# A change to a kernel

A Trainium2 kernel in Tile for eight cores. Each change is traced through the code before it is run; then its result is given, and at the end why.

## The inputs

From the reference program:

~~~python
D_MODEL = 1024
BATCH = 1
SEQ = 256
DEPTH = 2
N_A_LAYERS = DEPTH // 2
N_B_LAYERS = DEPTH - N_A_LAYERS
EPS = 1e-6
D_RNN = D_MODEL
RG_HEADS = 4
RG_BLOCK = D_RNN // RG_HEADS
CONV_W = 4
RG_C = 8.0
HEAD_DIM = 128
N_HEADS = D_MODEL // HEAD_DIM
D_ATT = N_HEADS * HEAD_DIM
MOBA_BLOCK = 256
MOBA_TOPK = 3
Q_CHUNK = 16
NEG_INF = -1e30
kernel_name = 'hawk_moba_yoco_hybrid'
_drawn_inputs = setup_float32
def setup_float32(seed: int = 0) -> dict:
    key = jax.random.key(0)
    ks = jax.random.split(key, 24)
    f32 = jnp.float32
    def nrm(k, shape, scale):
        return scale * jax.random.normal(k, shape, f32)
    a0 = jax.random.uniform(ks[12], (N_A_LAYERS, D_RNN), f32, 0.9, 0.999)
    s0 = a0 ** (1.0 / RG_C)
    return {
        'x': nrm(ks[0], (BATCH, SEQ, D_MODEL), 1.0),
        'c': nrm(ks[1], (BATCH, D_MODEL), 1.0),
        'mod_w': nrm(ks[2], (DEPTH, D_MODEL, 3 * D_MODEL), 0.5 * D_MODEL ** -0.5),
        'mod_b': nrm(ks[3], (DEPTH, 3 * D_MODEL), 0.02),
        'norm_g': 1.0 + nrm(ks[4], (DEPTH, D_MODEL), 0.02),
        'rg_w_in': nrm(ks[5], (N_A_LAYERS, D_MODEL, 2 * D_RNN), D_MODEL ** -0.5),
        'rg_conv_w': nrm(ks[6], (N_A_LAYERS, CONV_W, D_RNN), CONV_W ** -0.5),
        'rg_conv_b': nrm(ks[7], (N_A_LAYERS, D_RNN), 0.01),
        'rg_w_a': nrm(ks[8], (N_A_LAYERS, RG_HEADS, RG_BLOCK, RG_BLOCK), RG_BLOCK ** -0.5),
        'rg_b_a': nrm(ks[9], (N_A_LAYERS, D_RNN), 0.01),
        'rg_w_x': nrm(ks[10], (N_A_LAYERS, RG_HEADS, RG_BLOCK, RG_BLOCK), RG_BLOCK ** -0.5),
        'rg_b_x': nrm(ks[11], (N_A_LAYERS, D_RNN), 0.01),
        'rg_lambda': jnp.log(s0) - jnp.log1p(-s0),
        'rg_w_out': nrm(ks[13], (N_A_LAYERS, D_RNN, D_MODEL), D_RNN ** -0.5),
        'kv_norm_g': 1.0 + nrm(ks[14], (D_MODEL,), 0.02),
        'kv_mod_w': nrm(ks[15], (D_MODEL, 2 * D_MODEL), 0.5 * D_MODEL ** -0.5),
        'kv_mod_b': nrm(ks[16], (2 * D_MODEL,), 0.02),
        'w_kv': nrm(ks[17], (D_MODEL, 2 * D_ATT), D_MODEL ** -0.5),
        'att_w_in': nrm(ks[18], (N_B_LAYERS, D_MODEL, 2 * D_ATT), D_MODEL ** -0.5),
        'att_w_out': nrm(ks[19], (N_B_LAYERS, D_ATT, D_MODEL), D_ATT ** -0.5),
        'final_norm_g': 1.0 + nrm(ks[20], (D_MODEL,), 0.02),
    }
def setup_float32(seed=0):
    import zlib
    import numpy as np
    out = dict(_drawn_inputs(seed))
    spreads = {}
    factors = {'norm_g': 8.0,
     'rg_conv_b': 7.406,
     'rg_b_a': 8.0,
     'rg_b_x': 8.0,
     'kv_norm_g': 8.0,
     'kv_mod_b': 8.0,
     'final_norm_g': 2.957}
    for name, (base, spread) in spreads.items():
        noise = np.random.default_rng([zlib.crc32(name.encode()), seed]).standard_normal(out[name].shape)
        drawn = base * np.exp(spread * noise) if base else spread * noise
        out[name] = jnp.asarray(drawn.astype(out[name].dtype))
    for name, factor in factors.items():
        out[name] = (out[name] * factor).astype(out[name].dtype)
    return out
def setup_inputs():
    return {k: jnp.asarray(v).astype(jnp.bfloat16) for k, v in setup_float32(0).items()}
~~~

## The kernel

This version passes the check below.

~~~python
import concourse.bass as bass
from concourse import mybir
AF = mybir.ActivationFunctionType
ALU = mybir.AluOpType
AX = mybir.AxisListType
BF = mybir.dt.bfloat16
F32 = mybir.dt.float32
F16 = mybir.dt.float16
ALL = ("core_a", "core_b", "hbm")
G8 = [list(range(8))]
EPS = 1e-6
YS = 1.0 / 16
SC = 128.0 ** -0.5
QS = 1.0 / 64
def input_shard_spec():
    return {
        "c": (None, ALL),
        "mod_w": (None, ALL, None),
        "kv_mod_w": (ALL, None),
        "rg_conv_w": (None, None, ("core_a", "core_b")),
        "rg_conv_b": (None, ("core_a", "core_b")),
        "rg_w_a": (None, ("core_a", "core_b"), None, "hbm"),
        "rg_w_x": (None, ("core_a", "core_b"), None, "hbm"),
        "rg_b_a": (None, ALL),
        "rg_b_x": (None, ALL),
        "rg_lambda": (None, ALL),
        "rg_w_out": (None, None, ALL),
    }
def kernel(tc, ins, outs):
    nc = tc.nc
    with tc.tile_pool(name="sb", bufs=1) as sb, tc.tile_pool(
        name="ps", bufs=1, space=bass.MemoryType.PSUM
    ) as ps, tc.manual_schedule():
        _body(tc, nc, sb, ps, ins, outs)
def _body(tc, nc, sb, ps, ins, outs):
    V, S, P, T, Q = nc.vector, nc.scalar, nc.gpsimd, nc.tensor, nc.sync
    def st(name, shape, dt=BF):
        return sb.tile(list(shape), dt, name=name)
    def pt(name, shape, bank, dt=F32):
        return ps.tile(list(shape), dt, name=name, tag=f"b{bank}")
    def after(ins_, dep):
        tc.add_manual_dep(
            ins_.ins, dep.ins.name,
            mybir.DependencyInfo(mybir.DependencyClass.Sync, mybir.DependencyReason.DATA),
            reason="pace the loads",
        )
        return ins_
    cT = st("cT", [128, 1])
    wm0 = st("wm0", [128, 2048])
    xs = st("xs", [128, 2, 1024])
    prm = st("prm", [48, 128])
    prg = st("prg", [16, 128])
    prc = st("prc", [16, 128])
    prk = st("prk", [32, 128])
    wu = st("wu", [128, 8, 256])
    wg = st("wg", [128, 8, 128])
    wa = st("wa", [128, 2, 128])
    wx = st("wx", [128, 2, 128])
    wmr = st("wmr", [128, 6144])
    wo = st("wo", [128, 8, 128])
    wk = st("wk", [128, 4, 8, 128])
    w2 = st("w2", [128, 8, 1024])
    fg = st("fg", [128, 256])
    m0a = st("m0a", [128, 8, 16], F32)
    mra = st("mra", [128, 8, 40], F32)
    mga = st("mga", [128, 8, 8], F32)
    ya = [st(f"ya{h}", [128, 8, 128], F16) for h in range(2)]
    xa = st("xa", [128, 8, 2, 128], F16)
    sa = st("sa", [8, 2, 128])
    xr = st("xr", [128, 8, 32], F16)
    oa = st("oa", [128, 8, 32], F16)
    fa = st("fa", [128, 8, 256])
    Q.dma_start(out=cT[:], in_=ins["c"].rearrange("a p -> p a"))
    Q.dma_start(out=wm0[:], in_=ins["mod_w"][0, :, 0:2048])
    xv = ins["x"][0].rearrange("(t p) d -> p t d", p=128)
    for t in range(2):
        Q.dma_start(out=xs[:, t, :], in_=xv[:, t, :])
    P.dma_start(out=prm[0:48, :], in_=ins["mod_b"].rearrange("l (m p) -> (l m) p", p=128))
    S.dma_start(out=prg[:], in_=ins["norm_g"].rearrange("l (m p) -> (l m) p", p=128))
    S.preload_act_table_set("natural_log_exp_and_others")
    wz = st("wz", [128, 512])
    V.memset(wz[:], 0.0)
    ones = st("ones", [128, 128])
    V.memset(ones[:], 1.0)
    epsc = st("epsc", [128, 1], F32)
    V.memset(epsc[:], EPS)
    us = st("us", [128, 2, 260], F16)
    V.memset(us[:, :, 0:3], 0.0)
    ident = st("ident", [128, 128])
    P.affine_select(
        out=ident[:], in_=ones[:], pattern=[[1, 128]], compare_op=ALU.is_equal,
        fill=0.0, base=0, channel_multiplier=-1,
    )
    rows = {}
    at = 0
    for name, ap in (
        ("conv_w", ins["rg_conv_w"][0].rearrange("j (h p) -> (j h) p", p=128)),
        ("conv_b", ins["rg_conv_b"].rearrange("a (h p) -> (a h) p", p=128)),
        ("lam", ins["rg_lambda"]),
        ("b_a", ins["rg_b_a"]),
        ("b_x", ins["rg_b_x"]),
    ):
        n = ap.shape[0]
        rows[name] = (at, at + n)
        P.dma_start(out=prc[at : at + n, :], in_=ap[:, :])
        at += n
    nprc = at
    mkq = st("mkq", [128, 128])
    P.affine_select(
        out=mkq[:], in_=wz[:, 0:128], pattern=[[-1, 128]], compare_op=ALU.is_ge,
        fill=-1e30, base=0, channel_multiplier=1,
    )
    misc = pt("misc", [128, 512], 4)
    def warm(n, cols=256):
        for _ in range(n):
            T.matmul(misc[:, 256 : 256 + cols], lhsT=wz[:, 0:128], rhs=wz[:, 0:cols], start=True, stop=True)
    pid = Q.partition_id()
    vpid = V.partition_id()
    w_in = ins["rg_w_in"][0].rearrange("(k p) c -> p k c", p=128)
    def load_u(k):
        return Q.dma_start(out=wu[:, k : k + 4, :], in_=w_in[:, k : k + 4, bass.ds((pid // 2) * 256, 256)])
    load_u(0)
    warm(17)
    ce = st("ce", [128, 1], F32)
    V.tensor_scalar(ce[:], cT[:], -80.0, None, ALU.max)
    S.activation(ce[:], ce[:], AF.Exp, scale=-1.0)
    id8 = st("id8", [48, 48])
    V.tensor_scalar(id8[:], ident[0:48, 0:48], 0.125, None, ALU.mult)
    V.tensor_scalar(ce[:], ce[:], 1.0, None, ALU.add)
    V.reciprocal(ce[:], ce[:])
    cs = st("cs", [128, 1], F16)
    V.tensor_tensor(cs[:], ce[:], cT[:], ALU.mult)
    pr = st("pr", [128, 16], F32)
    ng = st("ng", [128, 16], F32)
    def par(name, a=0, b=None):
        lo, hi = rows[name]
        return pr[:, lo + a : (hi if b is None else lo + b)]
    cc_cm = tc.collective(
        replica_groups=G8,
        shared_outs=[t[:] for t in (m0a, mra, mga, ya[0], ya[1], xa, sa, xr, oa, fa)],
        sems=12,
    )
    with cc_cm as cc:
        sems = list(cc.sems)
        def ag(dst, src, pat="R p f -> S p R f", **kw):
            sem = sems.pop(0)
            inc = cc.remote_dma_broadcast_einops(dst, src, remote_sem=sem, repeat=pat, **kw)
            cc.wait_inc(sem, inc, acquire=[dst])
        def a2a(dst, src):
            sem = sems.pop(0)
            inc = cc.remote_dma_broadcast_einops(
                dst[:], src.rearrange("p (S s) -> p S s", S=8), remote_sem=sem, rearrange="R p S s -> S p R s")
            cc.wait_inc(sem, inc, acquire=[dst[:]])
        ngp = pt("ngp", [128, 16], 5)
        T.matmul(ngp[:], lhsT=prg[:], rhs=ident[0:16, 0:16], start=True, stop=True)
        V.tensor_copy(ng[:], ngp[:])
        T.matmul(misc[:, 128:144], lhsT=prm[0:48, :], rhs=id8[:, 0:16], start=True, stop=False)
        for m in range(16):
            mv = T.matmul(misc[:, 128 + m : 129 + m], lhsT=wm0[:, 128 * m : 128 * m + 128], rhs=cs[:], start=False, stop=(m == 15))
        m0s = st("m0s", [128, 16], F32)
        V.tensor_copy(m0s[:, 0:8], misc[:, 128:136])
        V.scalar_tensor_tensor(m0s[:, 8:16], misc[:, 136:144], 0.125, ng[:, 0:8], ALU.add, ALU.mult)
        ag(m0a[:], m0s[:])
        after(load_u(4), mv)
        Q.dma_start(out=wg[:], in_=w_in[:, :, bass.ds(pid * 128 + 1024, 128)])
        Q.dma_start(out=wa[:], in_=ins["rg_w_a"][0, 0].rearrange("(h p) c -> p h c", p=128))
        Q.dma_start(out=wx[:], in_=ins["rg_w_x"][0, 0].rearrange("(h p) c -> p h c", p=128))
        Q.dma_start(out=wmr[:, 0:1024], in_=ins["mod_w"][0, :, 2048:3072])
        Q.dma_start(out=wmr[:, 1024:3072], in_=ins["mod_w"][1, :, 0:2048])
        Q.dma_start(out=prk[0:16, :], in_=ins["kv_mod_b"].rearrange("(m p) -> m p", p=128))
        Q.dma_start(out=prk[16:24, :], in_=ins["kv_norm_g"].rearrange("(m p) -> m p", p=128))
        Q.dma_start(out=wmr[:, 3072:5120], in_=ins["kv_mod_w"][:, :])
        Q.dma_start(out=wo[:], in_=ins["rg_w_out"][0].rearrange("(p k) c -> p k c", k=8))
        w_qg = ins["att_w_in"][0].rearrange("(k p) (t c) -> p k t c", p=128, t=2)
        w_kv = ins["w_kv"].rearrange("(k p) (t c) -> p k t c", p=128, t=2)
        def load_k(i):
            src, t = ((w_qg, 0), (w_kv, 0), (w_kv, 1), (w_qg, 1))[i]
            return Q.dma_start(out=wk[:, i, :, :], in_=src[:, :, t, bass.ds(pid * 128, 128)])
        load_k(0)
        load_k(1)
        ss = st("ss", [128, 3], F32)
        sqj = st("sqj", [128, 2, 1024])
        S.activation(sqj[:, 0, :], xs[:, 0, :], AF.Square, accum_out=ss[:, 0:1])
        V.scalar_tensor_tensor(sqj[:, 1, 0:512], xs[:, 1, 0:512], 1.0, xs[:, 1, 0:512], ALU.mult, ALU.mult, accum_out=ss[:, 1:2])
        S.activation(sqj[:, 1, 512:1024], xs[:, 1, 512:1024], AF.Square, accum_out=ss[:, 2:3])
        V.tensor_tensor(ss[:, 1:2], ss[:, 1:2], ss[:, 2:3], ALU.add)
        xT = []
        for b in range(4):
            xT.append(pt(f"xT{b}", [128, 2, 256], b))
        for t in range(2):
            for k in range(8):
                T.matmul(xT[k // 2][:, k % 2, 128 * t : 128 * t + 128], lhsT=xs[:, t, 128 * k : 128 * k + 128],
                         rhs=ident[:], start=True, stop=True)
        prp = pt("prp", [128, 16], 6)
        T.matmul(prp[:, 0:nprc], lhsT=prc[0:nprc, :], rhs=ident[0:nprc, 0:nprc], start=True, stop=True)
        warm(4)
        m0 = st("m0", [128, 16], F32)
        V.tensor_reduce(m0[:], m0a[:].rearrange("p r m -> p m r"), AX.X, ALU.add)
        mh = st("mh", [128, 8], F16)
        V.tensor_copy(mh[:], m0[:, 0:8])
        rs = st("rs", [128, 2], F32)
        dg = st("dg", [128, 2, 128], F16)
        hT = [st(f"hT{k}", [128, 256], F16) for k in range(8)]
        def scale_h(k, eng):
            src = xT[k // 2][:, k % 2, :]
            if eng is V:
                V.tensor_scalar(hT[k][:], src, m0[:, 8 + k : 9 + k], None, ALU.mult)
            else:
                S.activation(hT[k][:], src, AF.Copy, scale=m0[:, 8 + k : 9 + k])
        y_ = st("spy", [128, 2], F32)
        sp = st("sp", [128, 1], F32)
        dgc = st("dgc", [128, 8, 128])
        cw = st("cw", [128, 2], F32)
        rsb = st("rsb", [128, 256], F32)
        cb = st("cb", [128, 2], F32)
        hb = st("hb", [128, 2], F32)
        scale_h(0, V)
        S.activation(rs[:], ss[:, 0:2], AF.Ln, scale=1.0 / 1024, bias=epsc[:])
        scale_h(1, S)
        S.activation(rs[:], rs[:], AF.Exp, scale=-0.5)
        scale_h(2, V)
        scale_h(3, S)
        V.tensor_copy(pr[:, 0:nprc], prp[:, 0:nprc])
        for t in range(2):
            V.tensor_scalar(dg[:, t, :], ident[:], rs[:, t : t + 1], None, ALU.mult)
        V.tensor_scalar(y_[:, 0:1], par("lam"), -1.0, None, ALU.mult)
        scale_h(5, S)
        scale_h(4, V)
        V.tensor_tensor(sp[:], y_[:, 0:1], par("lam"), ALU.min)
        scale_h(7, S)
        scale_h(6, V)
        for i in (1, 3, 5, 7):
            V.tensor_scalar(dgc[:, i, :], ident[:], par("conv_w", i, i + 1), None, ALU.mult)
        for i in (0, 2, 4):
            P.tensor_scalar(dgc[:, i, :], ident[:], par("conv_w", i, i + 1), None, ALU.mult)
        V.tensor_scalar(dgc[:, 6, :], ident[:], par("conv_w", 6, 7), None, ALU.mult)
        V.tensor_reduce(cw[:], pr[:, 0:8].rearrange("p (j h) -> p h j", h=2), AX.X, ALU.add)
        V.tensor_scalar(hb[:], pr[:, rows["b_a"][0] : rows["b_x"][1]], 0.5, None, ALU.mult)
        V.tensor_scalar(y_[:, 1:2], y_[:, 0:1], 0.0, None, ALU.max)
        up = [pt("upA", [128, 256], 5), pt("upB", [128, 256], 6)]
        gp = pt("gp", [128, 256], 7)
        rsp = pt("rsp", [128, 256], 0)
        bup = pt("bup", [128, 4], 1)
        for k in range(8):
            if k == 6:
                for t in range(2):
                    T.matmul(rsp[:, 128 * t : 128 * t + 128], lhsT=ones[:], rhs=dg[:, t, :], start=True, stop=True)
            for h in range(2):
                T.matmul(up[h][:], lhsT=wu[:, k, 128 * h : 128 * h + 128], rhs=hT[k][:], start=(k == 0), stop=(k == 7))
        S.activation(rsb[:], rsp[:], AF.Copy)
        S.activation(sp[:], sp[:], AF.Exp)
        S.activation(sp[:], sp[:], AF.Ln, bias=1.0)
        S.preload_act_table_set("exp_and_others")
        for h in range(2):
            for k in range(8):
                T.matmul(bup[:, h : h + 1], lhsT=wu[:, k, 128 * h : 128 * h + 128], rhs=mh[:, k : k + 1],
                         start=(k == 0), stop=(k == 7))
        for k in range(4):
            T.matmul(gp[:], lhsT=wg[:, k, :], rhs=hT[k][:], start=(k == 0), stop=False)
        for h in (1, 0):
            V.tensor_tensor(us[:, h, 3:259], up[h][:], rsb[:], ALU.mult)
            V.tensor_scalar(us[:, h, 0:3], bup[:, h : h + 1].to_broadcast([128, 3]), -1.0, None, ALU.mult)
        for h in (1, 0):
            V.scalar_tensor_tensor(cb[:, h : h + 1], cw[:, h : h + 1], bup[:, h : h + 1], par("conv_b", h, h + 1),
                                   ALU.mult, ALU.add)
        uc = st("uc", [128, 2, 256], F16)
        V.tensor_tensor(sp[:], sp[:], y_[:, 1:2], ALU.add)
        sp4 = st("sp4", [128, 1], F32)
        V.tensor_scalar(sp4[:], sp[:], -4.0, None, ALU.mult)
        cps = []
        for h in (1, 0):
            cp = pt(f"cp{h}", [128, 256], 2 + h)
            for j in range(4):
                T.matmul(cp[:], lhsT=dgc[:, 2 * j + h, :], rhs=us[:, h, j : j + 256], start=(j == 0), stop=(j == 3))
            cps.append(cp)
        S.activation(uc[:, 1, :], cps[0][:], AF.Identity, bias=cb[:, 1:2])
        V.tensor_scalar(uc[:, 0, :], cps[1][:], cb[:, 0:1], None, ALU.add)
        for k in range(4, 8):
            T.matmul(gp[:], lhsT=wg[:, k, :], rhs=hT[k][:], start=False, stop=(k == 7))
        bgp = pt("bgp", [128, 1], 0)
        for k in range(8):
            T.matmul(bgp[:], lhsT=wg[:, k, :], rhs=mh[:, k : k + 1], start=(k == 0), stop=(k == 7))
        gs_ = st("gs_", [128, 256], F32)
        bg = st("bg", [128, 2], F32)
        V.tensor_tensor(gs_[:], gp[:], rsb[:], ALU.mult)
        V.tensor_scalar(bg[:, 1:2], bgp[:], 0.5, None, ALU.mult)
        V.tensor_copy(bg[:, 0:1], bgp[:])
        rp = pt("rp", [128, 256], 5)
        ip = pt("ip", [128, 256], 6)
        T.matmul(rp[:], lhsT=wa[:, 1, :], rhs=uc[:, 1, :], start=True, stop=False)
        T.matmul(ip[:], lhsT=wx[:, 1, :], rhs=uc[:, 1, :], start=True, stop=False)
        T.matmul(rp[:], lhsT=wa[:, 0, :], rhs=uc[:, 0, :], start=False, stop=True)
        T.matmul(ip[:], lhsT=wx[:, 0, :], rhs=uc[:, 0, :], start=False, stop=True)
        tg = st("tg", [128, 256], F32)
        sg = st("sg", [128, 256], F32)
        tr = st("tr", [128, 256], F32)
        S.activation(tr[:], rp[:], AF.Tanh, scale=0.5, bias=hb[:, 0:1])
        ti = st("ti", [128, 256], F32)
        S.activation(ti[:], ip[:], AF.Tanh, scale=0.5, bias=hb[:, 1:2])
        aa = st("aa", [128, 256], F32)
        S.activation(aa[:], tr[:], AF.Exp, scale=sp4[:], bias=sp4[:])
        S.activation(tg[:], gs_[:], AF.Tanh, scale=0.5, bias=bg[:, 1:2])
        S.preload_act_table_set("sqrt_and_others")
        uo = st("uo", [128, 256], F32)
        V.scalar_tensor_tensor(
            uo[:], ti[:], 1.0, uc[:].rearrange("p h s -> p (h s)")[:, bass.ds((vpid % 2) * 256, 256)], ALU.add, ALU.mult
        )
        a2 = st("a2", [128, 256], F32)
        V.tensor_tensor(a2[:], aa[:], aa[:], ALU.mult)
        V.tensor_scalar(tg[:], tg[:], 1.0, None, ALU.add)
        V.scalar_tensor_tensor(sg[:], gs_[:], bg[:, 0:1], tg[:], ALU.add, ALU.mult)
        xo = st("xo", [128, 2, 128])
        V.tensor_copy(xo[:], xs[:, :, bass.ds(vpid * 128, 128)])
        sq = st("sq", [128, 256], F32)
        S.activation(sq[:], a2[:], AF.Sqrt, scale=-1.0, bias=1.0)
        S.preload_act_table_set("natural_log_exp_and_others")
        warm(8)
        pkp = pt("pkp", [128, 24], 2)
        T.matmul(pkp[:], lhsT=prk[0:24, :], rhs=ident[0:24, 0:24], start=True, stop=True)
        prkT = st("prkT", [128, 8], F32)
        V.tensor_copy(prkT[:], pkp[:, 16:24])
        T.matmul(misc[:, 32:56], lhsT=prm[0:48, :], rhs=id8[:, 16:40], start=True, stop=False)
        T.matmul(misc[:, 56:72], lhsT=prk[0:16, :], rhs=id8[0:16, 0:16], start=False, stop=False)
        for m in range(40):
            T.matmul(misc[:, 32 + m : 33 + m], lhsT=wmr[:, 128 * m : 128 * m + 128], rhs=cs[:], start=False, stop=(m == 39))
        bi = st("bi", [128, 256], F32)
        V.scalar_tensor_tensor(bi[:], uo[:], 0.5, sq[:], ALU.mult, ALU.mult)
        mrs = st("mrs", [128, 40], F32)
        V.tensor_copy(mrs[:], misc[:, 32:72])
        V.scalar_tensor_tensor(mrs[:, 16:24], misc[:, 48:56], 0.125, ng[:, 8:16], ALU.add, ALU.mult)
        V.scalar_tensor_tensor(mrs[:, 32:40], misc[:, 64:72], 0.125, prkT[:], ALU.add, ALU.mult)
        ag(mra[:], mrs[:])
        hs = st("hs", [128, 256], F32)
        ys = [st(f"ys{h}", [128, 128], F16) for h in range(2)]
        for h in range(2):
            sl = slice(128 * h, 128 * h + 128)
            V.tensor_tensor_scan(hs[:, sl], aa[:, sl], bi[:, sl], 0.0 if h == 0 else hs[:, 127:128], ALU.mult, ALU.add)
            yi = V.scalar_tensor_tensor(ys[h][:], hs[:, sl], 0.5 * YS, sg[:, sl], ALU.mult, ALU.mult)
            ag(ya[h][:], ys[h][:], "R (a b) f -> S (R a) b f", sizes={"b": 8})
        after(load_k(2), yi)
        xop = pt("xop", [128, 256], 3)
        for t in range(2):
            T.matmul(xop[:, 128 * t : 128 * t + 128], lhsT=xo[:, t, :], rhs=ident[:], start=True, stop=True)
        xoT = st("xoT", [128, 256], F32)
        S.activation(xoT[:], xop[:], AF.Copy)
        mr = st("mr", [128, 40], F32)
        V.tensor_reduce(mr[:], mra[:].rearrange("p r m -> p m r"), AX.X, ALU.add)
        mrb = st("mrb", [128, 40], F16)
        V.tensor_copy(mrb[:], mr[:])
        g0 = st("g0", [128, 1], F32)
        V.tensor_scalar(g0[:], mr[:, bass.ds(vpid, 1)], 1.0 / YS, None, ALU.mult)
        wks = st("wks", [128, 4, 8, 128], F16)
        SCOL = (16, 32, 32, 16)
        HCOL = (8, 24, 24, 8)
        def prescale(i, on_act):
            for k in range(8):
                m_ = mr[:, SCOL[i] + k : SCOL[i] + k + 1]
                if k in on_act:
                    S.activation(wks[:, i, k, :], wk[:, i, k, :], AF.Copy, scale=m_)
                else:
                    V.tensor_scalar(wks[:, i, k, :], wk[:, i, k, :], m_, None, ALU.mult)
        brp = pt("brp", [128, 512], 7)
        br = st("br", [1, 4, 128], F16)
        def bias_row(i):
            for k in range(8):
                T.matmul(brp[0:1, 128 * i : 128 * i + 128], lhsT=mrb[:, HCOL[i] + k : HCOL[i] + k + 1],
                         rhs=wk[:, i, k, :], start=(k == 0), stop=(k == 7))
        prescale(0, (1, 4, 6))
        warm(12)
        x1p = [pt("x1pA", [128, 128], 0), pt("x1pB", [128, 128], 1)]
        x1 = st("x1", [128, 256], F16)
        x1q = st("x1q", [128, 256])
        sqs = st("sqs", [1, 256])
        sqp = pt("sqp", [128, 256], 6)
        for h in range(2):
            sl = slice(128 * h, 128 * h + 128)
            for k in range(8):
                T.matmul(x1p[h][:], lhsT=wo[:, k, :], rhs=ya[h][:, k, :], start=(k == 0), stop=(k == 7))
            xi = V.scalar_tensor_tensor(x1[:, sl], x1p[h][:], g0[:], xoT[:, sl], ALU.mult, ALU.add)
            ag(xa[:, :, h, :], x1[:, sl])
            V.tensor_tensor(x1q[:, sl], x1[:, sl], x1[:, sl], ALU.mult)
        sqi = T.matmul(sqp[0:1, :], lhsT=ones[:, 0:1], rhs=x1q[:], start=True, stop=True)
        S.activation(sqs[:], sqp[0:1, :], AF.Copy)
        ag(sa[:].rearrange("p h s -> p (h s)"), sqs[:], "R p f -> S (R p) f")
        a2a(xr, x1[:])
        prescale(1, (1, 4, 6))
        bias_row(0)
        bias_row(1)
        S.activation(br[:, 0:2, :], brp[0:1, 0:256], AF.Copy)
        sco = pt("sco", [128, 3, 128], 0)
        T.matmul(sco[:, 0, :], lhsT=ident[:], rhs=mkq[:], start=True, stop=False)
        T.matmul(sco[:, 2, :], lhsT=ident[:], rhs=mkq[:], start=False, stop=False)
        after(load_k(3), sqi)
        Q.dma_start(out=wmr[:, 5120:6144], in_=ins["mod_w"][1, :, 2048:3072])
        w2v = ins["att_w_out"][0].rearrange("(k p) c -> p k c", p=128)
        for k in (0, 2, 4, 6):
            Q.dma_start(out=w2[:, k : k + 2, :], in_=w2v[:, k : k + 2, :])
        for j in range(4):
            Q.dma_start(
                out=fg[32 * j : 32 * j + 32, :],
                in_=ins["final_norm_g"][256 * j : 256 * j + 256].unsqueeze(0).to_broadcast([32, 256]),
            )
        def gate1():
            mgp = pt("mgp", [128, 8], 2)
            T.matmul(mgp[:], lhsT=prm[0:48, :], rhs=id8[:, 40:48], start=True, stop=False)
            for m in range(8):
                T.matmul(mgp[:, m : m + 1], lhsT=wmr[:, 5120 + 128 * m : 5248 + 128 * m], rhs=cs[:], start=False, stop=(m == 7))
            mgs = st("mgs", [128, 8], F32)
            V.tensor_copy(mgs[:], mgp[:])
            ag(mga[:], mgs[:])
        s1p = pt("s1p", [128, 256], 1)
        qp, kp, gp2 = pt("qp", [128, 256], 2), pt("kp", [128, 256], 3), pt("gp2", [128, 256], 5)
        vp = pt("vp", [128, 2, 128], 6)
        lnv = st("lnv", [128, 256], F32)
        r1b = st("r1b", [128, 256], F16)
        sd = st("sd", [1, 256], F16)
        qs, ks = st("qs", [128, 256], F16), st("ks", [128, 256], F16)
        vs = st("vs", [128, 2, 128], F16)
        g2 = st("g2", [128, 256], F32)
        rc = st("rc", [128, 2], F32)
        def xk(k):
            return xa[:, k, :, :].rearrange("p h s -> p (h s)")
        prescale(2, (1, 4, 6))
        for k in range(8):
            T.matmul(qp[:], lhsT=wks[:, 0, k, :], rhs=xk(k), start=(k == 0), stop=False)
        T.matmul(s1p[:], lhsT=ones[0:8, :], rhs=sa[:].rearrange("p h s -> p (h s)"), start=True, stop=True)
        for k in range(8):
            T.matmul(kp[:], lhsT=wks[:, 1, k, :], rhs=xk(k), start=(k == 0), stop=False)
        bias_row(2)
        for t in range(2):
            for k in range(8):
                T.matmul(vp[:, t, :], lhsT=xa[:, k, t, :], rhs=wks[:, 2, k, :], start=(k == 0 and t == 0), stop=False)
        S.activation(lnv[:], s1p[:], AF.Ln, scale=1.0 / 1024, bias=epsc[:])
        S.activation(sd[:], lnv[0:1, :], AF.Exp, scale=0.5)
        S.activation(r1b[:], lnv[:], AF.Exp, scale=-0.5)
        T.matmul(kp[:], lhsT=br[0:1, 1, :], rhs=sd[:], start=False, stop=True)
        T.matmul(qp[:], lhsT=br[0:1, 0, :], rhs=sd[:], start=False, stop=True)
        S.activation(qs[:], qp[:], AF.Copy, scale=QS)
        V.tensor_tensor(ks[:], kp[:], r1b[:], ALU.mult)
        for t in range(2):
            T.matmul(misc[:, t : t + 1], lhsT=r1b[0:1, 128 * t : 128 * t + 128], rhs=ones[0:1, 0:1], start=True, stop=True)
        V.tensor_copy(rc[:], misc[:, 0:2])
        rq = st("rq", [128, 2], F32)
        V.tensor_scalar(rq[:], rc[:], SC / QS, None, ALU.mult)
        S.activation(br[:, 2, :], brp[0:1, 256:384], AF.Copy)
        for t in range(2):
            T.matmul(vp[:, t, :], lhsT=sd[:, 128 * t : 128 * t + 128], rhs=br[0:1, 2, :], start=False, stop=(t == 1))
        for t in range(2):
            S.activation(vs[:, t, :], vp[:, t, :], AF.Copy, scale=rc[:, t : t + 1])
        T.matmul(sco[:, 1, :], lhsT=qs[:, 128:256], rhs=ks[:, 0:128], start=False, stop=False)
        T.matmul(sco[:, 2, :], lhsT=qs[:, 128:256], rhs=ks[:, 128:256], start=False, stop=False)
        T.matmul(sco[:, 0, :], lhsT=qs[:, 0:128], rhs=ks[:, 0:128], start=False, stop=True)
        bias_row(3)
        prescale(3, (1, 4, 6))
        S.activation(br[:, 3, :], brp[0:1, 384:512], AF.Copy)
        for k in range(8):
            T.matmul(gp2[:], lhsT=wks[:, 3, k, :], rhs=xk(k), start=(k == 0), stop=False)
        T.matmul(gp2[:], lhsT=br[0:1, 3, :], rhs=sd[:], start=False, stop=True)
        nm = st("nm", [128, 2], F32)
        ls = st("ls", [128, 2], F32)
        pe = st("pe", [128, 3, 128])
        V.tensor_reduce(nm[:, 1:2], sco[:, 1:3, :], AX.XY, ALU.max, negate=True)
        V.tensor_reduce(nm[:, 0:1], sco[:, 0, :], AX.X, ALU.max, negate=True)
        for t in (1, 0):
            V.tensor_tensor(nm[:, t : t + 1], nm[:, t : t + 1], rq[:, t : t + 1], ALU.mult)
        S.activation(pe[:, 1:3, :], sco[:, 1:3, :], AF.Exp, scale=rq[:, 1:2], bias=nm[:, 1:2], accum_out=ls[:, 1:2])
        S.activation(pe[:, 0, :], sco[:, 0, :], AF.Exp, scale=rq[:, 0:1], bias=nm[:, 0:1], accum_out=ls[:, 0:1])
        S.preload_act_table_set("exp_and_others")
        V.tensor_tensor(g2[:], gp2[:], r1b[:], ALU.mult)
        tg2 = st("tg2", [128, 256], F32)
        S.activation(tg2[:], g2[:], AF.Tanh, scale=0.5)
        li = st("li", [128, 2], F32)
        V.reciprocal(li[:], ls[:])
        dl = st("dl", [128, 2, 128])
        for t in range(2):
            V.tensor_scalar(dl[:, t, :], ident[:], li[:, t : t + 1], None, ALU.mult)
        gate1()
        pTp = pt("pTp", [128, 3, 128], 1)
        for i, t in ((0, 0), (1, 1), (2, 1)):
            T.matmul(pTp[:, i, :], lhsT=pe[:, i, :], rhs=dl[:, t, :], start=True, stop=True)
        pT = st("pT", [128, 3, 128])
        sg2 = st("sg2", [128, 256], F32)
        V.scalar_tensor_tensor(sg2[:], tg2[:], 1.0, g2[:], ALU.add, ALU.mult)
        V.tensor_copy(pT[:], pTp[:])
        op = pt("op", [128, 256], 7)
        T.matmul(op[:], lhsT=vs[:, 0, :], rhs=pT[:, 0:2, :], start=True, stop=False)
        T.matmul(op[:, 128:256], lhsT=vs[:, 1, :], rhs=pT[:, 2, :], start=False, stop=True)
        og = st("og", [128, 256], F16)
        V.scalar_tensor_tensor(og[:], op[:], 0.5 * YS, sg2[:], ALU.mult, ALU.mult)
        a2a(oa, og[:])
        S.preload_act_table_set("natural_log_exp_and_others")
        xrp = pt("xrp", [128, 256], 3)
        for j in range(4):
            for kk in range(2):
                T.matmul(xrp[32 * j : 32 * j + 32, 128 * kk : 128 * kk + 128], lhsT=xr[:, 2 * j + kk, :], rhs=ident[:],
                         start=True, stop=True, tile_position=(0, 32 * j))
        xrs = st("xrs", [128, 256], F32)
        S.activation(xrs[:], xrp[:], AF.Copy)
        blk = st("blk", [128, 4, 32], F32)
        blk1 = st("blk1", [128, 32], F32)
        V.tensor_reduce(blk1[:], ident[:].rearrange("p (a c) -> p c a", a=4), AX.X, ALU.add)
        for a in range(4):
            V.tensor_copy(blk[:, a, :], blk1[:])
        mg = st("mg", [128, 8], F16)
        mgf = st("mgf", [128, 8], F32)
        V.tensor_reduce(mgf[:], mga[:].rearrange("p r m -> p m r"), AX.X, ALU.add)
        V.tensor_copy(mg[:], mgf[:])
        gbp = pt("gbp", [128, 256], 5)
        for j in range(4):
            for kk in range(2):
                c0 = 2 * j + kk
                T.matmul(gbp[32 * j : 32 * j + 32, 128 * kk : 128 * kk + 128],
                         lhsT=mg[:, c0 : c0 + 1].to_broadcast([128, 32]), rhs=ident[:], start=True, stop=True,
                         tile_position=(0, 32 * j))
        gb = st("gb", [128, 256], F32)
        S.activation(gb[:], gbp[:], AF.Copy, scale=1.0 / YS)
        warm(10)
        fp = pt("fp", [128, 256], 2)
        for k in range(8):
            for j in range(4):
                T.matmul(fp[32 * j : 32 * j + 32, :], lhsT=oa[:, k, :], rhs=w2[:, k, 256 * j : 256 * j + 256],
                         start=(k == 0), stop=(k == 7), tile_position=(0, 32 * j))
        x2 = st("x2", [128, 256], F32)
        V.tensor_tensor(x2[:], fp[:], gb[:], ALU.mult)
        V.tensor_tensor(x2[:], x2[:], xrs[:], ALU.add)
        x2q = st("x2q", [128, 256])
        s2 = st("s2", [128, 1], F32)
        S.activation(x2q[:], x2[:], AF.Square, accum_out=s2[:])
        T.matmul(misc[:, 200:201], lhsT=blk[:].rearrange("p a c -> p (a c)"), rhs=s2[:], start=True, stop=True)
        r2 = st("r2", [128, 1], F32)
        S.activation(r2[:], misc[:, 200:201], AF.Ln, scale=1.0 / 1024, bias=epsc[:])
        S.activation(r2[:], r2[:], AF.Exp, scale=-0.5)
        ob = st("ob", [128, 256])
        V.scalar_tensor_tensor(ob[:], x2[:], r2[:], fg[:], ALU.mult, ALU.mult)
        ag(fa[:], ob[:])
    outv = outs[0][0].rearrange("(r s) (j c) -> j s r c", s=32, j=4)
    for j in range(4):
        (Q if j % 2 == 0 else S).dma_start(out=outv[j], in_=fa[32 * j : 32 * j + 32, :, :])
~~~

## The check

Each version is built for the chip and then run in the instruction-level simulator with its race detector on. The run must end, and the outputs must be finite and agree with the reference within bounds. A version can fail by a data race, a semaphore race, a deadlock, NaN or inf, wrong values, a read of memory that it has not written, or a refusal by the build. The simulator fills memory that was never written with NaN and refuses most reads of bytes that still belong to an earlier tile. Tile gives a tile its slot at its first write; tiles of one tag take their slots in the order in which the code first writes them, while other ready work may be reordered; a deadlock over slots is found when the kernel is built.

## Change 1, to the kernel above

~~~diff
--- before.py
+++ after.py
@@ -70,6 +70,17 @@
     xr = st("xr", [128, 8, 32], F16)
     oa = st("oa", [128, 8, 32], F16)
     fa = st("fa", [128, 8, 256])
+    with tc.collective(
+        replica_groups=G8,
+        shared_outs=[t[:] for t in (m0a, mra, mga, ya[0], ya[1], xa, sa, xr, oa, fa)],
+        sems=12,
+    ) as cc:
+        _rest(**locals())
+    outv = outs[0][0].rearrange("(r s) (j c) -> j s r c", s=32, j=4)
+    for j in range(4):
+        (Q if j % 2 == 0 else S).dma_start(out=outv[j], in_=fa[32 * j : 32 * j + 32, :, :])
+def _rest(tc, nc, sb, ps, ins, outs, V, S, P, T, Q, st, pt, after, cT, wm0, xs, prm, prg, prc, prk, wu, wg, wa, wx,
+          wmr, wo, wk, w2, fg, m0a, mra, mga, ya, xa, sa, xr, oa, fa, cc):
     Q.dma_start(out=cT[:], in_=ins["c"].rearrange("a p -> p a"))
     Q.dma_start(out=wm0[:], in_=ins["mod_w"][0, :, 0:2048])
     xv = ins["x"][0].rearrange("(t p) d -> p t d", p=128)
@@ -135,12 +146,7 @@
     def par(name, a=0, b=None):
         lo, hi = rows[name]
         return pr[:, lo + a : (hi if b is None else lo + b)]
-    cc_cm = tc.collective(
-        replica_groups=G8,
-        shared_outs=[t[:] for t in (m0a, mra, mga, ya[0], ya[1], xa, sa, xr, oa, fa)],
-        sems=12,
-    )
-    with cc_cm as cc:
+    if True:
         sems = list(cc.sems)
         def ag(dst, src, pat="R p f -> S p R f", **kw):
             sem = sems.pop(0)
@@ -178,6 +184,7 @@
             return Q.dma_start(out=wk[:, i, :, :], in_=src[:, :, t, bass.ds(pid * 128, 128)])
         load_k(0)
         load_k(1)
+        load_k(2)
         ss = st("ss", [128, 3], F32)
         sqj = st("sqj", [128, 2, 1024])
         S.activation(sqj[:, 0, :], xs[:, 0, :], AF.Square, accum_out=ss[:, 0:1])
@@ -214,21 +221,21 @@
         rsb = st("rsb", [128, 256], F32)
         cb = st("cb", [128, 2], F32)
         hb = st("hb", [128, 2], F32)
+        S.activation(rs[:], ss[:, 0:2], AF.Ln, scale=1.0 / 1024, bias=epsc[:])
+        S.activation(rs[:], rs[:], AF.Exp, scale=-0.5)
         scale_h(0, V)
-        S.activation(rs[:], ss[:, 0:2], AF.Ln, scale=1.0 / 1024, bias=epsc[:])
-        scale_h(1, S)
-        S.activation(rs[:], rs[:], AF.Exp, scale=-0.5)
-        scale_h(2, V)
+        scale_h(2, S)
+        scale_h(1, V)
         scale_h(3, S)
         V.tensor_copy(pr[:, 0:nprc], prp[:, 0:nprc])
         for t in range(2):
             V.tensor_scalar(dg[:, t, :], ident[:], rs[:, t : t + 1], None, ALU.mult)
         V.tensor_scalar(y_[:, 0:1], par("lam"), -1.0, None, ALU.mult)
-        scale_h(5, S)
+        scale_h(6, S)
         scale_h(4, V)
         V.tensor_tensor(sp[:], y_[:, 0:1], par("lam"), ALU.min)
         scale_h(7, S)
-        scale_h(6, V)
+        scale_h(5, V)
         for i in (1, 3, 5, 7):
             V.tensor_scalar(dgc[:, i, :], ident[:], par("conv_w", i, i + 1), None, ALU.mult)
         for i in (0, 2, 4):
@@ -241,12 +248,13 @@
         gp = pt("gp", [128, 256], 7)
         rsp = pt("rsp", [128, 256], 0)
         bup = pt("bup", [128, 4], 1)
-        for k in range(8):
-            if k == 6:
+        ORD = (0, 2, 1, 3, 6, 4, 7, 5)
+        for k in ORD:
+            if k == 7:
                 for t in range(2):
                     T.matmul(rsp[:, 128 * t : 128 * t + 128], lhsT=ones[:], rhs=dg[:, t, :], start=True, stop=True)
             for h in range(2):
-                T.matmul(up[h][:], lhsT=wu[:, k, 128 * h : 128 * h + 128], rhs=hT[k][:], start=(k == 0), stop=(k == 7))
+                T.matmul(up[h][:], lhsT=wu[:, k, 128 * h : 128 * h + 128], rhs=hT[k][:], start=(k == 0), stop=(k == 5))
         S.activation(rsb[:], rsp[:], AF.Copy)
         S.activation(sp[:], sp[:], AF.Exp)
         S.activation(sp[:], sp[:], AF.Ln, bias=1.0)
@@ -337,7 +345,7 @@
             V.tensor_tensor_scan(hs[:, sl], aa[:, sl], bi[:, sl], 0.0 if h == 0 else hs[:, 127:128], ALU.mult, ALU.add)
             yi = V.scalar_tensor_tensor(ys[h][:], hs[:, sl], 0.5 * YS, sg[:, sl], ALU.mult, ALU.mult)
             ag(ya[h][:], ys[h][:], "R (a b) f -> S (R a) b f", sizes={"b": 8})
-        after(load_k(2), yi)
+        after(load_k(3), yi)
         xop = pt("xop", [128, 256], 3)
         for t in range(2):
             T.matmul(xop[:, 128 * t : 128 * t + 128], lhsT=xo[:, t, :], rhs=ident[:], start=True, stop=True)
@@ -366,7 +374,7 @@
                 T.matmul(brp[0:1, 128 * i : 128 * i + 128], lhsT=mrb[:, HCOL[i] + k : HCOL[i] + k + 1],
                          rhs=wk[:, i, k, :], start=(k == 0), stop=(k == 7))
         prescale(0, (1, 4, 6))
-        warm(12)
+        warm(10)
         x1p = [pt("x1pA", [128, 128], 0), pt("x1pB", [128, 128], 1)]
         x1 = st("x1", [128, 256], F16)
         x1q = st("x1q", [128, 256])
@@ -376,9 +384,9 @@
             sl = slice(128 * h, 128 * h + 128)
             for k in range(8):
                 T.matmul(x1p[h][:], lhsT=wo[:, k, :], rhs=ya[h][:, k, :], start=(k == 0), stop=(k == 7))
-            xi = V.scalar_tensor_tensor(x1[:, sl], x1p[h][:], g0[:], xoT[:, sl], ALU.mult, ALU.add)
+            V.scalar_tensor_tensor(x1[:, sl], x1p[h][:], g0[:], xoT[:, sl], ALU.mult, ALU.add)
             ag(xa[:, :, h, :], x1[:, sl])
-            V.tensor_tensor(x1q[:, sl], x1[:, sl], x1[:, sl], ALU.mult)
+        V.tensor_tensor(x1q[:], x1[:], x1[:], ALU.mult)
         sqi = T.matmul(sqp[0:1, :], lhsT=ones[:, 0:1], rhs=x1q[:], start=True, stop=True)
         S.activation(sqs[:], sqp[0:1, :], AF.Copy)
         ag(sa[:].rearrange("p h s -> p (h s)"), sqs[:], "R p f -> S (R p) f")
@@ -390,8 +398,7 @@
         sco = pt("sco", [128, 3, 128], 0)
         T.matmul(sco[:, 0, :], lhsT=ident[:], rhs=mkq[:], start=True, stop=False)
         T.matmul(sco[:, 2, :], lhsT=ident[:], rhs=mkq[:], start=False, stop=False)
-        after(load_k(3), sqi)
-        Q.dma_start(out=wmr[:, 5120:6144], in_=ins["mod_w"][1, :, 2048:3072])
+        after(Q.dma_start(out=wmr[:, 5120:6144], in_=ins["mod_w"][1, :, 2048:3072]), sqi)
         w2v = ins["att_w_out"][0].rearrange("(k p) c -> p k c", p=128)
         for k in (0, 2, 4, 6):
             Q.dma_start(out=w2[:, k : k + 2, :], in_=w2v[:, k : k + 2, :])
@@ -426,33 +433,30 @@
         T.matmul(s1p[:], lhsT=ones[0:8, :], rhs=sa[:].rearrange("p h s -> p (h s)"), start=True, stop=True)
         for k in range(8):
             T.matmul(kp[:], lhsT=wks[:, 1, k, :], rhs=xk(k), start=(k == 0), stop=False)
-        bias_row(2)
-        for t in range(2):
-            for k in range(8):
-                T.matmul(vp[:, t, :], lhsT=xa[:, k, t, :], rhs=wks[:, 2, k, :], start=(k == 0 and t == 0), stop=False)
         S.activation(lnv[:], s1p[:], AF.Ln, scale=1.0 / 1024, bias=epsc[:])
         S.activation(sd[:], lnv[0:1, :], AF.Exp, scale=0.5)
         S.activation(r1b[:], lnv[:], AF.Exp, scale=-0.5)
         T.matmul(kp[:], lhsT=br[0:1, 1, :], rhs=sd[:], start=False, stop=True)
         T.matmul(qp[:], lhsT=br[0:1, 0, :], rhs=sd[:], start=False, stop=True)
+        bias_row(2)
         S.activation(qs[:], qp[:], AF.Copy, scale=QS)
+        prescale(3, (1, 4, 6))
         V.tensor_tensor(ks[:], kp[:], r1b[:], ALU.mult)
         for t in range(2):
             T.matmul(misc[:, t : t + 1], lhsT=r1b[0:1, 128 * t : 128 * t + 128], rhs=ones[0:1, 0:1], start=True, stop=True)
         V.tensor_copy(rc[:], misc[:, 0:2])
         rq = st("rq", [128, 2], F32)
         V.tensor_scalar(rq[:], rc[:], SC / QS, None, ALU.mult)
-        S.activation(br[:, 2, :], brp[0:1, 256:384], AF.Copy)
-        for t in range(2):
-            T.matmul(vp[:, t, :], lhsT=sd[:, 128 * t : 128 * t + 128], rhs=br[0:1, 2, :], start=False, stop=(t == 1))
-        for t in range(2):
-            S.activation(vs[:, t, :], vp[:, t, :], AF.Copy, scale=rc[:, t : t + 1])
         T.matmul(sco[:, 1, :], lhsT=qs[:, 128:256], rhs=ks[:, 0:128], start=False, stop=False)
         T.matmul(sco[:, 2, :], lhsT=qs[:, 128:256], rhs=ks[:, 128:256], start=False, stop=False)
         T.matmul(sco[:, 0, :], lhsT=qs[:, 0:128], rhs=ks[:, 0:128], start=False, stop=True)
+        S.activation(br[:, 2, :], brp[0:1, 256:384], AF.Copy)
+        for t in range(2):
+            for k in range(8):
+                T.matmul(vp[:, t, :], lhsT=xa[:, k, t, :], rhs=wks[:, 2, k, :], start=(k == 0 and t == 0), stop=False)
+        for t in range(2):
+            T.matmul(vp[:, t, :], lhsT=sd[:, 128 * t : 128 * t + 128], rhs=br[0:1, 2, :], start=False, stop=(t == 1))
         bias_row(3)
-        prescale(3, (1, 4, 6))
-        S.activation(br[:, 3, :], brp[0:1, 384:512], AF.Copy)
         for k in range(8):
             T.matmul(gp2[:], lhsT=wks[:, 3, k, :], rhs=xk(k), start=(k == 0), stop=False)
         T.matmul(gp2[:], lhsT=br[0:1, 3, :], rhs=sd[:], start=False, stop=True)
@@ -465,23 +469,26 @@
             V.tensor_tensor(nm[:, t : t + 1], nm[:, t : t + 1], rq[:, t : t + 1], ALU.mult)
         S.activation(pe[:, 1:3, :], sco[:, 1:3, :], AF.Exp, scale=rq[:, 1:2], bias=nm[:, 1:2], accum_out=ls[:, 1:2])
         S.activation(pe[:, 0, :], sco[:, 0, :], AF.Exp, scale=rq[:, 0:1], bias=nm[:, 0:1], accum_out=ls[:, 0:1])
+        S.activation(br[:, 3, :], brp[0:1, 384:512], AF.Copy)
+        for t in range(2):
+            S.activation(vs[:, t, :], vp[:, t, :], AF.Copy, scale=rc[:, t : t + 1])
         S.preload_act_table_set("exp_and_others")
+        li = st("li", [128, 2], F32)
+        V.reciprocal(li[:], ls[:])
+        dl = st("dl", [128, 2, 128])
+        for t in range(2):
+            V.tensor_scalar(dl[:, t, :], ident[:], li[:, t : t + 1], None, ALU.mult)
         V.tensor_tensor(g2[:], gp2[:], r1b[:], ALU.mult)
         tg2 = st("tg2", [128, 256], F32)
         S.activation(tg2[:], g2[:], AF.Tanh, scale=0.5)
-        li = st("li", [128, 2], F32)
-        V.reciprocal(li[:], ls[:])
-        dl = st("dl", [128, 2, 128])
-        for t in range(2):
-            V.tensor_scalar(dl[:, t, :], ident[:], li[:, t : t + 1], None, ALU.mult)
         gate1()
         pTp = pt("pTp", [128, 3, 128], 1)
         for i, t in ((0, 0), (1, 1), (2, 1)):
             T.matmul(pTp[:, i, :], lhsT=pe[:, i, :], rhs=dl[:, t, :], start=True, stop=True)
         pT = st("pT", [128, 3, 128])
+        V.tensor_copy(pT[:], pTp[:])
         sg2 = st("sg2", [128, 256], F32)
         V.scalar_tensor_tensor(sg2[:], tg2[:], 1.0, g2[:], ALU.add, ALU.mult)
-        V.tensor_copy(pT[:], pTp[:])
         op = pt("op", [128, 256], 7)
         T.matmul(op[:], lhsT=vs[:, 0, :], rhs=pT[:, 0:2, :], start=True, stop=False)
         T.matmul(op[:, 128:256], lhsT=vs[:, 1, :], rhs=pT[:, 2, :], start=False, stop=True)
@@ -489,18 +496,6 @@
         V.scalar_tensor_tensor(og[:], op[:], 0.5 * YS, sg2[:], ALU.mult, ALU.mult)
         a2a(oa, og[:])
         S.preload_act_table_set("natural_log_exp_and_others")
-        xrp = pt("xrp", [128, 256], 3)
-        for j in range(4):
-            for kk in range(2):
-                T.matmul(xrp[32 * j : 32 * j + 32, 128 * kk : 128 * kk + 128], lhsT=xr[:, 2 * j + kk, :], rhs=ident[:],
-                         start=True, stop=True, tile_position=(0, 32 * j))
-        xrs = st("xrs", [128, 256], F32)
-        S.activation(xrs[:], xrp[:], AF.Copy)
-        blk = st("blk", [128, 4, 32], F32)
-        blk1 = st("blk1", [128, 32], F32)
-        V.tensor_reduce(blk1[:], ident[:].rearrange("p (a c) -> p c a", a=4), AX.X, ALU.add)
-        for a in range(4):
-            V.tensor_copy(blk[:, a, :], blk1[:])
         mg = st("mg", [128, 8], F16)
         mgf = st("mgf", [128, 8], F32)
         V.tensor_reduce(mgf[:], mga[:].rearrange("p r m -> p m r"), AX.X, ALU.add)
@@ -514,7 +509,19 @@
                          tile_position=(0, 32 * j))
         gb = st("gb", [128, 256], F32)
         S.activation(gb[:], gbp[:], AF.Copy, scale=1.0 / YS)
-        warm(10)
+        xrp = pt("xrp", [128, 256], 3)
+        for j in range(4):
+            for kk in range(2):
+                T.matmul(xrp[32 * j : 32 * j + 32, 128 * kk : 128 * kk + 128], lhsT=xr[:, 2 * j + kk, :], rhs=ident[:],
+                         start=True, stop=True, tile_position=(0, 32 * j))
+        warm(5)
+        xrs = st("xrs", [128, 256], F32)
+        S.activation(xrs[:], xrp[:], AF.Copy)
+        blk = st("blk", [128, 4, 32], F32)
+        blk1 = st("blk1", [128, 32], F32)
+        V.tensor_reduce(blk1[:], ident[:].rearrange("p (a c) -> p c a", a=4), AX.X, ALU.add)
+        for a in range(4):
+            V.tensor_copy(blk[:, a, :], blk1[:])
         fp = pt("fp", [128, 256], 2)
         for k in range(8):
             for j in range(4):
@@ -533,6 +540,3 @@
         ob = st("ob", [128, 256])
         V.scalar_tensor_tensor(ob[:], x2[:], r2[:], fg[:], ALU.mult, ALU.mult)
         ag(fa[:], ob[:])
-    outv = outs[0][0].rearrange("(r s) (j c) -> j s r c", s=32, j=4)
-    for j in range(4):
-        (Q if j % 2 == 0 else S).dma_start(out=outv[j], in_=fa[32 * j : 32 * j + 32, :, :])
~~~

### Trace

1. The hunks in order.
   - Hunk 1: `tc.collective(...)` opens right after the tiles are declared. The rest moves into `_rest(**locals())`, and the output DMAs follow the `with`.
   - Hunk 2: `with cc_cm as cc:` becomes `if True:`.
   - Hunk 3: `load_k(2)` is issued beside `load_k(1)` and fills `wk[:, 2]`.
   - Hunk 4: `rs` Ln/Exp move ahead of `scale_h`; V now takes k = 0, 1, 4, 5 and S takes 2, 3, 6, 7.
   - Hunk 5: the `up` loop runs over `ORD`; `rsp` (bank 0) goes at k == 7, and stop moves to k == 5.
   - Hunks 6 and 7: `load_k(3)` now paces on `yi`; `warm(12)` becomes `warm(10)`.
   - Hunk 8: `x1q` becomes one multiply over 256 columns.
   - Hunk 9: the `wmr[:, 5120:6144]` load waits on `sqi`.
   - Hunk 10: `bias_row(2)`, the `vp` matmuls (bank 6), `prescale(3)` and the copy into `br[:, 2, :]` move; the copy into `br[:, 3, :]` leaves this place.
   - Hunk 11: the copy into `br[:, 3, :]` and the `vs` copies land after the `pe` exponentials; `li`/`dl` move up, and the `pT` copy precedes `sg2`.
   - Hunks 12 and 13: `xrp` (bank 3), `xrs`, `blk` move after `gb`; `warm(10)` becomes `warm(5)`.
   - Hunk 14: the output DMAs leave the end.

2. Hunks 1, 2 and 14. Does `_rest(**locals())` match its signature? At the call `_body` holds `tc, nc, sb, ps, ins, outs, V, S, P, T, Q, st, pt, after`, the tiles `cT` to `fa`, and `cc`. `outv` and `j` are not yet bound, and the comprehension variables `h` and `t` do not leak. The parameter list names exactly this set. `xv`, `pid`, `vpid`, `w_in` and `misc` are all created inside `_rest`. The output DMAs need `outs`, `Q`, `S` and `fa`, all bound in `_body`. The semaphore uses are m0a, two ya, mra, two xa, sa, xr, mga, oa and fa: 11 pops of 12. This closes.

3. Hunk 3 and hunk 6. Who fills `wk[:, 2]` and `wk[:, 3]`? `load_k(2)` uses index 2, `(w_kv, 1)`, and `load_k(3)` uses `(w_qg, 1)`. Each index 0 to 3 is loaded once, and each reader (`prescale(2)`, `bias_row(2)`, `bias_row(3)`, `prescale(3)`) stands later in the code. `yi` in `load_k(3)` is the h = 1 instruction and exists by then. Hunk 9's `sqi` is already assigned too, and its columns 5120:6144 are first read in `gate1()`. These close on code order.

4. Hunk 4. Is each `hT[k]` written once? V has 0, 1, 4, 5; S has 2, 3, 6, 7: eight distinct values. `rs` is written by Ln from `ss[:, 0:2]`, which is complete, then by Exp, before V builds `dg`. `pr` is copied before `par("lam")`. Nothing is read early.

5. Hunk 5. Trips: first k = 0 with start=True; middle k = 6 with both flags false; at k = 7 the two `rsp` matmuls go first; last k = 5 with stop=True. All eight values occur once. The Trainium skill's PSUM page says a `first_mm` matmul clears the bits of its bank on the written quadrants. `rsp` is in bank 0 and `up` in banks 5 and 6, so the open groups keep their bits. `rsp` takes bank 0 from `xT0`, whose readers are `scale_h(0, V)` and `scale_h(1, V)`, both earlier in the code. `up[1]` takes bank 6 after the `pr` copy from `prp`, which does not wait on these matmuls. No slot cycle appears.

6. Hunk 8. `x1q` is read by `sqi` after both halves of `x1` exist and the single multiply covers columns 0:256. Closed. The `warm` counts change only repeats into `misc[:, 256:512]`, which no code reads.

7. Hunk 10, the `br` rows. `br` is `[1, 4, 128]`. Its writers, in the new code order, are:
   - `S.activation(br[:, 0:2, :], brp[0:1, 0:256], AF.Copy)`, before `sco`;
   - `S.activation(br[:, 2, :], brp[0:1, 256:384], AF.Copy)`, after the `sco` matmuls;
   - `S.activation(br[:, 3, :], brp[0:1, 384:512], AF.Copy)`, after both `pe` activations.

   The readers are `br[0:1, 1, :]` and `br[0:1, 0, :]` for `kp` and `qp`: written. `br[0:1, 2, :]` is read by the two `vp` matmuls after its copy: written.

8. Does the reader of row 3 still follow its writer? The sequence now reads `bias_row(3)`, eight `gp2` matmuls, then `T.matmul(gp2[:], lhsT=br[0:1, 3, :], rhs=sd[:], start=False, stop=True)`. That line is unmoved context. The copy which used to stand before the `gp2` loop is deleted there and reappears after `S.activation(pe[:, 0, :], ...)`. In code order the read therefore precedes the only write of row 3. Dependencies are taken from the traced order, so the later copy becomes a write-after-read behind the matmul, not its producer. The matmul has no wait on that copy.

9. Could other bytes stand in row 3? `br` is one `sb` tile with bufs=1 and its own name, written earlier only in elements 0:256 (rows 0, 1) and 256:384 (row 2). Bytes of elements 384:512 were written by nobody: `st` gives each name its own slot, and no memset of `br` is printed. Under the check's stated behaviour they are NaN. K = 1 in this matmul, so every one of the 128 output partitions of `gp2` takes one unwritten element times `sd`.

10. Where it would go: `g2 = gp2 * r1b`, then `tg2`, `sg2`, `og`, the `a2a` to `oa`, `fp`, `x2` and `fa`. NaN would reach every output if the read itself were not what stops the run. The read is the first event.

11. The rest of hunks 10 and 11. `vp` opens with start=True at k = 0, t = 0 and its bias follows the loop; `vs` reads `vp` afterwards and is read by `op` later still. `prescale(3)` fills `wks[:, 3]` before the `gp2` loop. `op` takes bank 7 after the last `brp` read. `dl` has `ls` from both exponentials. `pT` and `sg2` merely swap.

12. Hunks 12 and 13. `xrp` takes bank 3 from `kp`, last read by the `ks` multiply, and `xrs` and `blk` are written before `x2` and the `misc[:, 200:201]` matmul read them. No new fault.

13. Forecast: structure, order lists and bank handoffs hold. The certain fault on every schedule is the matmul on `br[0:1, 3, :]`, traced before the copy that fills it. It should be met as a read of never-written memory; NaN would be its consequence if the read is let through.

Verdict before the run: it reads memory that it has not written, or goes out of bounds (chance of passing: 2 in 100).

### Result

The version read memory that it had not written, or went out of bounds.

~~~text
concourse.bass_interp.WorkerFailure: Worker process crashed during simulation: 1 (exit code 1), 2 (exit code 1), 3 (exit code 1), 4 (exit code 1), 5 (exit code 1), 6 (exit code 1), 8 (exit code 1)
Worker 1 raised RuntimeError: Attempt to read data for sbuf tensor br_509 (id: 89) accessed memory that's uninitialized
(The other workers' errors are in this exception's `raised`, and on stderr.)
~~~

## Trying a fix

Step 8 found this fault: `br_509` in the message is the tile `br`, and its unwritten part is row 3, elements 384:512. A repair must trace the copy first; moving the `gp2` bias matmul below it keeps the early `pe` exponentials.

~~~diff
--- before.py
+++ after.py
@@ -460,5 +460,4 @@
         for k in range(8):
             T.matmul(gp2[:], lhsT=wks[:, 3, k, :], rhs=xk(k), start=(k == 0), stop=False)
-        T.matmul(gp2[:], lhsT=br[0:1, 3, :], rhs=sd[:], start=False, stop=True)
         nm = st("nm", [128, 2], F32)
         ls = st("ls", [128, 2], F32)
@@ -471,4 +470,5 @@
         S.activation(pe[:, 0, :], sco[:, 0, :], AF.Exp, scale=rq[:, 0:1], bias=nm[:, 0:1], accum_out=ls[:, 0:1])
         S.activation(br[:, 3, :], brp[0:1, 384:512], AF.Copy)
+        T.matmul(gp2[:], lhsT=br[0:1, 3, :], rhs=sd[:], start=False, stop=True)
         for t in range(2):
             S.activation(vs[:, t, :], vp[:, t, :], AF.Copy, scale=rc[:, t : t + 1])
~~~

The copy now precedes its only reader, which waits for it, and `g2` still reads `gp2` after the closing matmul. The accumulation in bank 5 stays open longer, but no other matmul enters that bank and none stands between on TensorE, so no queue cycle appears. The remaining risk is a race or wrong values from the early opening of the collective or another moved line, which the stopped run could not show. Chance of passing: 90 in 100.

The patched version passed the check.

The run confirms that the patch cures the fault, and it bears on the change as a whole; no hunk was tested alone, and the patched version was not run on a chip. It gives up finishing `gp2` before the `pe` exponentials, since its last matmul waits for the copy behind them. Moving the copy back above the `gp2` loop would also mend it, at the cost of that part of the change.

## Why change 1 failed

The deciding rule is the check's own, that memory must be written before it is read. A dependency runs from the access that the code issues first, so a copy issued after its reader cannot feed it. Before the change the row's copy stood between `bias_row(3)` and the `gp2` loop, ahead of the closing matmul.

A chip would be harmed too (not run): nothing makes the matmul wait for row 3, so whatever those bytes hold, times `sd`, is added to the gate's pre-activation `gp2`, from which every output follows.

The trace in hindsight. The forecast was right. Steps 7 to 9 decided it: the list of `br` writers against its readers showed the fault, and the message agrees. Recounted: 11 semaphore pops of 12, eight distinct values in `ORD`, four `hT` tiles per engine. Step 10 followed NaN only conditionally, and the refused read came first. The patched version passes with the moved collective, the changed order and the bank handoffs unaltered, which settles those doubts for the simulator only. No second fault showed.

To carry over. When a write is moved later past other work, look up every instruction that reads the written elements and needs the new values, and check that it still stands after the write in the code; a slice of a tile can be unwritten although the tile's other rows are written.
